# A change to a kernel

A Trainium2 kernel in raw Bass. Each change is traced through the code before it is run; then its result is given, and at the end why.

## The inputs

From the reference program:

~~~python
D_MODEL = 2048
BATCH = 1
SEQ = 256
DEPTH = 2
EPS = 1e-6
LRU_HEADS = 12
LRU_HEAD_DIM = 128
LRU_WIDTH = LRU_HEADS * LRU_HEAD_DIM
CONV_WIDTH = 4
LRU_C = 8.0
DIL_PATTERNS = ((128, 1), (512, 4), (2048, 16))
N_DIL = 3
ATT_HEADS_PER_GROUP = 4
ATT_HEAD_DIM = 128
ATT_HEADS = N_DIL * ATT_HEADS_PER_GROUP
ATT_WIDTH = ATT_HEADS * ATT_HEAD_DIM
ATT_OUT = ATT_HEADS_PER_GROUP * ATT_HEAD_DIM
EVEN_SIZES = (LRU_WIDTH, LRU_WIDTH, ATT_WIDTH, ATT_WIDTH, ATT_WIDTH, ATT_OUT)
EVEN_IN = 2 * LRU_WIDTH + 3 * ATT_WIDTH + ATT_OUT
EVEN_OUT = LRU_WIDTH + ATT_OUT
GLA_HEADS = 4
GLA_DK = 128
GLA_DV = 256
GLA_KW = GLA_HEADS * GLA_DK
GLA_VW = GLA_HEADS * GLA_DV
GLA_RANK = 16
GLA_TAU = 16.0
GLA_CHUNK = 64
SG_GROUPS = 4
SG_GROUP_DIM = 256
SG_WIDTH = SG_GROUPS * SG_GROUP_DIM
SG_CHUNK = 128
ODD_SIZES = (GLA_KW, GLA_KW, GLA_VW, GLA_RANK, GLA_VW, SG_WIDTH, SG_WIDTH, SG_WIDTH)
ODD_IN = 2 * GLA_KW + 2 * GLA_VW + GLA_RANK + 3 * SG_WIDTH
ODD_OUT = GLA_VW + SG_WIDTH
def setup_inputs(seed=0):
    out = dict(first_inputs(seed))
    for name, value in second_inputs(seed + 1).items():
        if name != "x":
            out[name + "_2"] = value
    return out
def setup_inputs(seed=0):
    import zlib
    import numpy as np
    out = dict(_drawn_inputs(seed))
    spreads = {}
    factors = {'hgrn_norm_g_2': 8.0, 'gdn_norm_g_2': 8.0, 'nsa_cmp_pos_2': 6.089}
    for name, (base, spread) in spreads.items():
        noise = np.random.default_rng([zlib.crc32(name.encode()), seed]).standard_normal(out[name].shape)
        drawn = base * np.exp(spread * noise) if base else spread * noise
        out[name] = __import__('jax').numpy.asarray(drawn.astype(out[name].dtype))
    for name, factor in factors.items():
        out[name] = (out[name] * factor).astype(out[name].dtype)
    return out
~~~

## The kernel

This version passes the check below. Parts that the changes do not touch are left out, as marked.

~~~python
from contextlib import ExitStack
import numpy as np
import concourse.bass as bass
from concourse import mybir
F32 = mybir.dt.float32
F32R = mybir.dt.float32r
I32 = mybir.dt.int32
ALU = mybir.AluOpType
ACT = mybir.ActivationFunctionType
AX = mybir.AxisListType
MUL, ADD, SUB, MAX, MIN = ALU.mult, ALU.add, ALU.subtract, ALU.max, ALU.min
D = 2048
# ... lines 13 to 49 left out
def constants():
# ... lines 51 to 53 left out
    for level in range(7):
        h = 1 << level
        parts.append((s // (2 * h) == t // (2 * h)) & (s // h != t // h))
    parts.append(np.full((128, 1), EPS))
    parts.append(np.full((128, 8), -0.5))
    return np.concatenate([np.asarray(x, np.float32) for x in parts], axis=1)
def distances():
    out = []
    big = 1e32
    for dil, most in ((1, 128), (4, 512), (16, 2048), (1, 512)):
        for base, n in ((0, 128), (128, 256)):
            d = base + np.arange(128)[:, None] - np.arange(n)[None, :]
            ok = (d >= 0) & (d <= most) & (d % dil == 0)
            out.append(np.where(ok, d, big))
    for keep in (False, True):
        for base in (0, 128):
            d = base + np.arange(128)[:, None] - (16 * np.arange(15)[None, :] + 31)
            v = (d >= 0) if keep else np.where(d >= 0, d, big)
            out += [v, np.zeros((128, 1))]
    return np.concatenate([np.asarray(x, np.float32) for x in out], axis=1)
def bc(ap, shape):
    return ap.to_broadcast(shape)
def inst(ap, i):
    return ap[:, i * 128:(i + 1) * 128]
def halves(ap):
    return ap.rearrange("p (c n) -> p c n", c=2)
def by_tile(ap):
    return ap.rearrange("p (h a t) -> p a h t", h=4, a=2)
def heads(ap):
    return ap.rearrange("p (h t) -> p h t", t=128)
def later(ap, h):
    return ap.rearrange("p (m n) -> p m n", n=2 * h)[:, :, h:2 * h]
def first(ap, h):
    return ap.rearrange("p (m n) -> p m n", n=2 * h)[:, :, 0:h]
def mixed(a, b, h):
    n = a.shape[1]
    return bass.AP(a.tensor, a.offset, [list(a.ap[0]), [2 * h, n // (2 * h)], [b.offset - a.offset + h, 2], [1, h]])
def packed(ap, h):
    return ap.rearrange("p (m n) -> p m n", n=h)
def skew(n, m):
    for t in range(n + m - 1):
        yield [(s, t - s) for s in reversed(range(m)) if 0 <= t - s < n]
class Bank:
    def __init__(self, i, n, t):
        self.i, self.n, self.t = i, n, t
SHARED = {
# ... lines 100 to 111 stand in the diff
class Values:
    def __init__(self, nc, ctx):
        self.nc, self.ctx = nc, ctx
        self.sems = {}
        self.value = {}
        self.banks = {}
        self.counted = False
        self.again()
    def again(self):
        self.n = {}
    def sem(self, name):
        if name not in self.sems:
            self.sems[name] = self.ctx.enter_context(self.nc.semaphore(name))
        return self.sems[name]
    def add(self, name, by, key):
        sem = COUNTED_ON.get(name, name)
        self.n[sem] = self.n.get(sem, 0) + by
        self.value[(name, *key)] = (sem, self.n[sem])
        return sem, self.n[sem]
class Blank:
    def op(self, *args, **kw):
        return self
    activation = tensor_tensor = tensor_scalar = scalar_tensor_tensor = tensor_copy = reciprocal = op
    tensor_reduce = copy_predicated = tensor_tensor_scan = memset = preload_act_table_set = op
    matmul = transpose = dma_start = wait_ge = then_inc = op
def whole(n):
    return -(-n // 128) * 128
class Memory:
    def __init__(self, nc, ctx, a):
        self.nc, self.ctx, self.a = nc, ctx, a
        sb = self.sb
        self.raw = [sb(f"raw{i}", [128, TILE])[:, :] for i in range(NRAW)]
        self.hi = [sb(f"whi{i}", [128, HALF], F32R)[:, :] for i in range(NSPLIT)]
        self.lo = [sb(f"wlo{i}", [128, HALF], F32R)[:, :] for i in range(NSPLIT)]
        self.x = sb("xres", [128, 2, D])
        self.xx = sb("xx", [128, 2, 16, 256], F32R)
        self.xhi, self.xlo = self.xx[:, 0, :, :], self.xx[:, 1, :, :]
        self.cst = sb("cst", [128, whole(C_N)])
        self.col = sb("col", [128, whole(COL_N)])
        self.st = sb("st", [128, 768])
        self.sq = sb("sq", [128, 512])
        self.rb = sb("rb", [128, 256])
        self.banks = [ctx.enter_context(nc.psum_tensor(f"ps{i}", [128, 512], F32))[:, :] for i in range(8)]
        self.ident = self.cst[:, C_ID:C_ID + 128]
# ... lines 156 to 174 left out
    def lev(self, level):
        return self.cst[:, C_LEV + level * 128:C_LEV + (level + 1) * 128]
# ... lines 177 to 215 left out
    def layer3(self, own):
        ar = self.sb("l3", [128, 20864], F32, own)[:, :]
# ... lines 218 to 232 left out
        self.l3_dt = take(1536)
# ... lines 234 to 237 left out
        self.l3_mx = take(1024)
# ... lines 239 to 282 left out
class Lane:
# ... lines 284 to 293 left out
    def wait_ge(self, *event):
        if event not in self.k.value:
            assert not self.k.counted, event
            return
        name, n = self.k.value[event]
        if self.seen.get(name, 0) < n:
            self.seen[name] = n
            self.e.wait_ge(self.k.sem(name), n)
    def up(self, name, *key, frees=()):
        self.last = self.k.add(name, 1, key)
        for b in frees:
            self.k.value["free", b.i, b.n] = self.last
        return self.k.sem(self.last[0]), 1
# ... lines 307 to 317 left out
    def bank(self, *key):
        return self.k.banks[key]
# ... lines 320 to 363 left out
    def heads(self, n):
        if self.placed == n:
            while ("o", 8 * n + 7) not in self.f:
                self.step()
            self.place_heads(n)
# ... lines 369 to 404 left out
            e.dma_start(ov[:, tt, ns], m.x[:, tt, ns]).then_inc(*self.landed("stored", i))
        self.wait_ge("stored", 4)
class Pool(Lane):
    def rsqrt(self, n, *key):
        m = self.m
        self.wait_ge("var", *key)
        self.e.tensor_tensor(m.cell(n, "rs", *key), m.cell(n, "var", *key), m.cst[:, C_HALF:C_HALF + n],
                             ALU.pow).then_inc(*self.up("rstd", *key))
    def load(self, name, out, in_, *events):
        for event in events:
            self.wait_ge(*event)
        self.e.dma_start(out, in_).then_inc(*self.landed("l_" + name))
    def headnorm(self, nh, tag):
        for tt in range(2):
            self.rsqrt(nh, tag, tt)
    def layer1(self):
        m, a = self.m, self.m.a
        self.wait_ge("const_in")
        self.rsqrt(2, "x0")
        self.load("wa", m.l1_vt[:, 0, :], a["ev_wa"])
        self.load("wi", m.l1_vt[:, 1, :], a["ev_wi"])
        self.load("dm", m.l1_dm[:, 0:M_N], a["dist"], ("l1_y", 2))
        self.rsqrt(2, "x1")
        self.ends("l1")
    def layer2(self):
        m, a = self.m, self.m.a
        self.wait_all("l1")
        self.load("hn", m.l2_hn[:, :], a["head_norm"])
        self.load("vn", m.l2_vn[:, :], a["v_norm"])
        self.load("ws", m.l2_w[:, :], a["w_s"])
        self.load("wal", m.l2_e[1][0:16, 0:512], a["w_alpha"])
        self.headnorm(4, "gla")
        for tt in range(2):
            self.rsqrt(4, "gate", tt)
        self.load("fn", m.l2_fn, a["final_norm"], ("acc", "od_out", 0, 3), ("turn_lo", "l2_u", 6))
        self.rsqrt(2, "fin")
        self.ends("l2")
    def post_root(self, norm, src, nbs, gpost, loaded):
        self.rsqrt(1, norm, 0)
        for nb in nbs:
            if nb == 3:
                self.rsqrt(1, norm, 1)
            ns = slice(nb * 512, (nb + 1) * 512)
            self.wait_ge("square", norm, 1, nb)
# ... lines 449 to 471 stand in the diff
        self.headnorm(4, "hg1")
        self.post_root("m3", m.l3_m, (2, 3), m.l3_gpost, "l_gbc3")
        self.ends("l3")
    def layer4(self):
        m, a = self.m, self.m.a
        self.wait_all("f0")
        self.load("dm4", m.l4_dm[:, :], a["dist4"])
        self.load("w2", m.l4_w2, a["cmp_w2"])
        for i in range(2):
            self.load(f"w1_0{i}", m.l4_w1[i], a["cmp_w1"][i])
        self.rsqrt(2, "x4")
        for i in range(2):
            self.load(f"w1_1{i}", m.l4_w1[i], a["cmp_w1"][2 + i], ("cmp_h", 0, i, 3))
        self.load("gbc4", m.l4_gpost, a["g_post11"], ("cmp_vc",))
        self.post_root("m4", m.l4_m, (2, 3), m.l4_gpost, "l_gbc4")
        self.ends("l4")
    def ffn(self, layer):
        m, a = self.m, self.m.a
        tag = f"f{layer}"
        self.wait_all("l3" if layer == 0 else "l4")
        self.load("gbc" + tag, m.f_g, a[f"g_post{layer}3"])
        self.rsqrt(2, "x3" if layer == 0 else "x5")
        if layer == 0:
            self.post_root("m" + tag, m.f_m, (3,), m.f_g, "l_gbc" + tag)
        else:
            self.headnorm(1, "m" + tag)
        self.ends(tag)
    def program(self):
        self.layer1()
        self.layer2()
        self.layer3()
        self.ffn(0)
        self.layer4()
        self.ffn(1)
class Scalar(Lane):
    def split(self, i):
        m = self.m
        name, ti, off, w, total = m.pieces[i]
        t = m.tile_of[i]
        if i:
            self.wait_ge(f"raw{t % NRAW}", t)
        if i == 0:
            self.wait_ge("raw_first")
# ... lines 515 to 517 left out
        self.e.activation(m.hi[i % NSPLIT][:, 0:w], m.raw[t % NRAW][:, off:off + w], ACT.Copy).then_inc(*self.up("hi", i))
# ... lines 519 to 528 left out
    def x_hi(self, norm, i, gain):
# ... lines 530 to 532 left out
        for j in range(2):
            c = 2 * i + j
            self.e.activation(m.xhi[:, c, :], b.t[:, j * 256:(j + 1) * 256], ACT.Copy, scale=gain(c)).then_inc(
# ... lines 536 to 590 left out
    def x_hi2(self, norm, i, tt, name):
# ... lines 592 to 594 left out
        for j in range(2):
            c = 2 * i + j
            self.e.activation(m.xhi[:, c, tt * 128:(tt + 1) * 128], b.t[:, j * 128:(j + 1) * 128], ACT.Copy,
# ... lines 598 to 619 left out
    def turn(self, tag, c0, nch, read):
        m, e = self.m, self.e
        for c in range(0, nch, 2):
# ... lines 623 to 625 left out
            e.activation(m.xhi[:, c0 + c:c0 + c + 2, :], halves(b.t), ACT.Copy).then_inc(*self.up("turn_hi", tag, c))
            yield
    def to_lhs(self, tag, src, c, n, *events):
# ... lines 629 to 631 left out
        self.e.activation(m.xhi[:, c:c + n, :], src, ACT.Copy).then_inc(*self.up("lhs_hi", tag, c))
    def evict(self, out, tag, nb, q, scale=None, func=ACT.Copy):
# ... lines 634 to 638 left out
    def out_part(self, tag, part, ks, dst=None, last=False, first=True, norm=None, held=False):
        m, e = self.m, self.e
        for nb in range(2 if held else 4):
            self.proj(len(ks))
            ns = slice(nb * 512, (nb + 1) * 512)
            for tt in range(2):
                xs = (m.x if dst is None else dst)[:, tt, ns]
                if dst is not None and first:
                    self.wait_ge("acc", tag, part, nb)
                    b = self.bank("acc", tag, part, nb, tt)
                    e.activation(xs, b.t, ACT.Copy).then_inc(*self.up("evicted", tag, nb, tt, frees=[b]))
# ... lines 650 to 662 left out
    def decayed(self, tag, g):
        m, e = self.m, self.e
        for now in skew(9, 3):
            for s, it in now:
                h = 1 << max(it - 1, 0)
                if s == 0 and 0 < it < 8:
# ... lines 669 to 671 left out
                    e.activation(m.l3_y[it % 2].rearrange("p (m c n) -> p m c n", c=2, n=h),
                                 mixed(m.l3_s[:, 0:512], m.l3_t[:, 512:1024], h), ACT.Copy).then_inc(
                        *self.up("da_y", tag, it))
                if s == 2 and it in (6, 7):
# ... lines 676 to 678 left out
                    src, dst = heads(b.t), heads(m.l3_c)
                    for j in range(128 // h):
                        ps, ts = slice(j * h, j * h + h), slice((j ^ 1) * h, (j ^ 1) * h + h)
                        e.activation(dst[ps, :, ts], src[ps, :, ts], ACT.Copy).then_inc(
                            *self.up("da_block", tag, it, j, frees=[b] if j + 1 == 128 // h else ()))
                if s == 2 and it == 8:
                    self.wait_ge("da_mm", tag, 8)
                    b = self.bank("da_mm", tag, 8)
                    e.activation(m.l3_hc, b.t, ACT.Copy).then_inc(*self.up("da_cross", tag, frees=[b]))
            yield
        for tt in range(2):
# ... lines 690 to 692 left out
            e.activation(m.l3_ho[:, tt, :], b.t, ACT.Copy).then_inc(*self.up("da_out", tag, tt, frees=[b]))
# ... lines 694 to 752 left out
        R, I, TH = m.l1_r, m.l1_i, m.l1_xa
# ... lines 754 to 796 left out
    def attention1(self):
        m, e = self.m, self.e
        for t in range(8 * 2 + 5):
# ... lines 800 to 804 left out
            if t >= 5 and t % 2 == 1 and (t - 5) // 2 < 8:
# ... lines 806 to 813 left out
                e.activation(pt[:, 0:w], b.t[:, 0:w], ACT.Copy).then_inc(*self.up("l1_moved", it, 0, frees=[b]))
                if n > 4:
                    b = self.bank("l1_pT", it, 1)
                    e.activation(pt[:, 512:n * 128], b.t[:, 0:(n - 4) * 128], ACT.Copy).then_inc(
# ... lines 818 to 860 left out
    def gla_attention(self):
# ... lines 862 to 874 left out
        e.activation(Ac[:, :], b.t, ACT.Copy).then_inc(*self.up("da_cross", "gla", frees=[b]))
        yield
        for tt in range(2):
            for g in range(0, 4, 2):
# ... lines 879 to 881 left out
                e.activation(o[:, tt, g * 256:(g + 2) * 256], b.t, ACT.Copy).then_inc(
# ... lines 883 to 940 left out
        for H in range(2):
# ... lines 942 to 985 left out
    def block_tokens(self, dst, tag, nb, z=None):
# ... lines 987 to 990 left out
        for tt in range(2):
            if z is not None:
                self.wait_ge("conv", 1, z, 3, 3)
            self.evict(dst[:, tt, :], tag, nb, tt, self.m.cell(2, "scale_x2")[:, tt:tt + 1],
                       ACT.Silu if tag == "l3_g" else ACT.Copy)
    def conv(self, H, parts=(0, 1, 2)):
        m, e = self.m, self.e
        for part in parts:
            dst = m.l3_qk[:, 4 * part:4 * part + 4, :] if part < 2 else m.l3_vt
            for c0 in (0, 2):
                for ch in (c0, c0 + 1):
# ... lines 1002 to 1006 left out
                    e.activation(dst[:, ch, :], m.l3_z[:, part * 4 + ch, 0:256], ACT.Copy,
                                 scale=m.c("gdn_conv", part * 8 + H * 4 + ch)).then_inc(*self.up("conv0", H, part, ch))
# ... lines 1009 to 1014 left out
    def silu_part(self, H, part):
# ... lines 1016 to 1018 left out
        self.e.activation(p, p, ACT.Silu).then_inc(*self.up("gd_silu", H, part))
    def gdn(self, H):
        m, e = self.m, self.e
        qk, sm, DT, Tm, Tt, U = m.l3_qk, m.l3_sm, m.l3_dt, m.l3_tm, m.l3_tt, m.l3_mx
# ... lines 1023 to 1027 left out
        if H == 0:
# ... lines 1029 to 1031 left out
            e.activation(bsv, b.t[:, 0:128].rearrange("p (a n) -> p a n", a=2)[:, :, 0:16], ACT.Copy).then_inc(
# ... lines 1033 to 1045 left out
        for hh in range(0, 4, 2):
            yield
        if H == 0:
            yield
            self.wait_ge("small_sum")
            b = self.bank("small_sum")
            e.activation(sm[:, :, 24:32], b.t[:, 0:16].rearrange("p (a n) -> p a n", a=2), ACT.Copy).then_inc(
                *self.up("small", 5, frees=[b]))
            yield
        for now in skew(4, 3):
            for s, g in now:
                dst = DT[:, (g % 3) * 512:(g % 3) * 512 + 512]
                if s == 0:
                    x2 = qk[:, 2 * g:2 * g + 2, :].rearrange("p c n -> p (c n)")
                    self.wait_ge("gd_silu", H, g // 2)
                    if g >= 3:
                        self.wait_ge("gd_unit", H, g - 3)
                    e.activation(dst, x2, ACT.Square).then_inc(*self.up("gd_sq", H, g))
                if s == 2:
                    self.wait_ge("gd_ss", H, g)
                    b = self.bank("gd_ss", H, g)
                    e.activation(dst, b.t, ACT.Ln, bias=m.cst[:, C_EPS:C_EPS + 1]).then_inc(
                        *self.up("gd_ln", H, g, frees=[b]))
                    self.wait_ge("gd_ln", H, g)
                    e.activation(dst, dst, ACT.Exp, scale=-0.5).then_inc(*self.up("gd_root", H, g))
            yield
        for now in skew(4, 3):
            yield
        self.wait_ge("gd_kb", H, 3)
        e.activation(DT, DT, ACT.Exp).then_inc(*self.up("gd_decay", H))
        yield
        for now in skew(8, 2):
            yield
        yield
        for g in range(2):
            self.wait_ge("gd_tT", H, g)
            b = self.bank("gd_tT", H, g)
            e.activation(Tm[:, g * 512:(g + 1) * 512], b.t, ACT.Copy).then_inc(*self.up("gd_tm", H, 0, g, frees=[b]))
        for level in range(1, 7):
            yield
            w = 1 << level
            if level == 1:
                self.wait_ge("gd_tm", H, 0, 1)
            else:
# ... lines 1090 to 1098 stand in the diff
        b = self.bank("gd_u0", H)
        e.activation(U[:, 0:512], b.t, ACT.Copy).then_inc(*self.up("gd_u", H, 0, frees=[b]))
        yield
        yield
        self.wait_ge("gd_u1", H)
        b = self.bank("gd_u1", H)
        e.activation(U[:, 512:1024], b.t, ACT.Copy).then_inc(*self.up("gd_u", H, 1, frees=[b]))
        self.f.add("mid")
        yield
        for tt in range(2):
            self.wait_ge("gd_o", H, tt)
            b = self.bank("gd_o", H, tt)
            e.activation(m.l3_vb[:, tt, :], b.t, ACT.Copy).then_inc(*self.up("gd_out", H, tt, frees=[b]))
        yield from self.headnorm(f"gd{H}", m.l3_vb, 4, 128, DT, ("gd_out", H, 1))
        self.ends(f"gd{H}")
    def hgrn_gates(self, g):
        f = self.m.l3_f[g]
        self.wait_ge("scaled", "l3_f", g, 1)
        self.e.activation(f, f, ACT.Sigmoid).then_inc(*self.up("hg_sig", g))
    def hgrn(self, g):
        m, e = self.m, self.e
        if g == 0:
            self.hgrn_gates(0)
        yield
        yield
        yield from self.decayed(f"hg{g}", g)
        yield
        yield from self.headnorm(f"hg{g}", m.l3_ho, 4, 128, m.l3_hsq, ("da_out", f"hg{g}", 1))
        if g == 0:
            self.hgrn_gates(1)
        self.ends(f"hg{g}")
        if g:
            yield from self.turn("l3_o1", 4, 4, lambda c: ("acc", "l3_v", 1))
    def layer4(self):
        m, e = self.m, self.e
        for tag, dst in (("l4_vs", m.l4_vs), ("l4_vw", m.l4_vw)):
            self.proj(4)
            if tag == "l4_vs":
                self.wait_all("f0")
                self.wait_ge("rstd", "x4")
            for tt in range(2):
                self.evict(dst[:, tt, :], tag, 0, tt, m.cell(2, "rs", "x4")[:, tt:tt + 1])
            if tag == "l4_vs":
                self.proj(4)
# ... lines 1143 to 1152 left out
        e.activation(m.l4_gl[:, :, :], b.t[:, 0:128].rearrange("p (a n) -> p a n", a=2)[:, :, 0:48], ACT.Copy).then_inc(
# ... lines 1154 to 1162 left out
        for n in range(4):
            self.heads(n)
# ... lines 1165 to 1175 left out
    def compress(self):
        m, e = self.m, self.e
        for which in range(2):
# ... lines 1179 to 1189 left out
            if which == 0:
                e.activation(m.l4_kcm[:, 0:60], b.t[:, 0:60], ACT.Copy).then_inc(*self.up("cmp_kc", frees=[b]))
            else:
                self.wait_ge("l4_zero")
                e.activation(m.l4_vcm[0:15, :], b.t[0:15, :], ACT.Copy).then_inc(*self.up("cmp_vc", frees=[b]))
    def attention4(self):
        m, e = self.m, self.e
        for t in range(32 * 2 + 5):
            if t >= 6 and t % 2 == 0 and (t - 6) // 2 < 32:
# ... lines 1199 to 1202 left out
                e.activation(m.l4_q[:, h, qt * 128:(qt + 1) * 128], b.t[:, 0:128], ACT.Copy).then_inc(
                    *self.up("l4_o", it, frees=[b]))
                self.f.add(("o", it))
            if t >= 5 and t % 2 == 1 and (t - 5) // 2 < 32:
# ... lines 1207 to 1214 left out
                e.activation(pt[:, 0:w], b.t[:, 0:w], ACT.Copy).then_inc(*self.up("l4_moved", it, 0, frees=[b]))
                b = self.bank("l4_pT", it, 1)
                e.activation(pt[0:15, 512:640], b.t[0:15, 0:128], ACT.Copy).then_inc(*self.up("l4_moved", it, 1, frees=[b]))
# ... lines 1218 to 1230 left out
    def turned(self, tag, i, nb, half):
        m = self.m
        yield
        for tt in range(2):
# ... lines 1235 to 1238 left out
            self.e.activation(m.f_hh[:, 4 * i:4 * i + 4, tt * 128:(tt + 1) * 128], b.t.rearrange("p (c n) -> p c n", c=4),
                              ACT.Copy).then_inc(*self.up("f_hi", tag, nb, tt))
            yield
    def ffn(self, layer):
# ... lines 1243 to 1246 left out
        for half, blocks in enumerate((range(0, 6), range(6, 11))):
# ... lines 1248 to 1261 left out
            for nb in range(4):
# ... lines 1263 to 1267 left out
                for tt in range(2):
                    ms = m.f_m[:, tt, nb * 512:(nb + 1) * 512]
                    b = self.bank("acc", "down" + tag, half, nb, tt)
                    if half == 0:
                        e.activation(ms, b.t, ACT.Copy).then_inc(*self.up("f_m0", tag, nb, tt, frees=[b]))
# ... lines 1273 to 1289 left out
class Vector(Lane):
# ... lines 1291 to 1471 left out
    def evict(self, out, tag, nb, q, scale=None):
# ... lines 1473 to 1476 left out
        r = bc(m.rb[:, :].unsqueeze(1), [128, 2, 256])
# ... lines 1478 to 1488 left out
    def evict_pair(self, out, tag, nb, q, scale=None):
# ... lines 1490 to 1497 left out
        r = bc(m.rb[:, :].unsqueeze(1), [128, 2, 256])
# ... lines 1499 to 1548 left out
    def headnorm(self, tag, o, nh, dv, gb, gate, sq, *events):
# ... lines 1550 to 1558 left out
        for tt in range(2):
# ... lines 1560 to 1562 left out
            e.tensor_tensor(oo, oo, bc(r.unsqueeze(2), [128, nh, dv]), MUL).then_inc(*self.up("hn", tag, tt, 0))
# ... lines 1564 to 1568 left out
            g = gb if gb.shape[1] == n else bc(gb.unsqueeze(1), [128, nh, dv])
# ... lines 1570 to 1575 left out
    def gated_norm(self, tag, o, gb, n, sq):
# ... lines 1577 to 1580 left out
        for tt in range(2):
            g4 = gate[:, tt, :].rearrange("p (h e) -> p h e", h=4)
            e.tensor_tensor(g4, g4, bc(gb.unsqueeze(1), [128, 4, 128]), MUL).then_inc(*self.up("hn", tag, tt))
# ... lines 1584 to 1589 left out
        for tt in range(2):
# ... lines 1591 to 1593 left out
            for h in range(4):
                hs = slice(h * 128, (h + 1) * 128)
                t = e.scalar_tensor_tensor(out=gate[:, tt, hs], in0=o[:, tt, hs], scalar=r[:, h:h + 1], in1=gate[:, tt, hs],
# ... lines 1597 to 1600 left out
    def decayed(self, tag, g):
        m, e = self.m, self.e
        S, T, C, At = m.l3_s, m.l3_t, m.l3_c, m.l3_ha
        ident, strict = (m.cst[:, c:c + 128] for c in (C_ID, C_TRI - 1))
        four = lambda ap: bc(ap.unsqueeze(1), [128, 4, 128])
        D, at = m.l3_d, 0
        for now in skew(9, 3):
            for s, it in now[::-1]:
                if s == 0 and it > 1:
# ... lines 1610 to 1620 left out
                    e.tensor_tensor(a, a, bc(pair[:, i, 1:2], [128, n, w]), MUL)
                    e.tensor_tensor(b, b, bc(pair[:, j, 0:1], [128, n, w]), MUL).then_inc(*self.up("da_up", tag, it))
                if s == 2 and it == 0:
                    self.wait_ge("da_mm", tag, 0, 1)
                    b0, b1 = (self.bank("da_mm", tag, 0, tt) for tt in range(2))
                    e.tensor_tensor(heads(At[:, 0:512]), heads(b0.t), four(ident), MUL).then_inc(
                        *self.up("da_diag", tag, frees=[b0]))
                    e.copy_predicated(heads(C), four(ident.bitcast(I32)), heads(b1.t)).then_inc(
                        *self.up("da_put", tag, 0, frees=[b1]))
                if s == 2 and 0 < it < 6:
# ... lines 1631 to 1633 left out
                    e.copy_predicated(heads(C), four(m.lev(it - 1).bitcast(I32)), heads(b.t)).then_inc(
                        *self.up("da_put", tag, it, frees=[b]))
                if s == 2 and it == 8:
                    self.wait_ge("da_diag", tag)
                    self.wait_ge("da_block", tag, 7, 1)
                    e.copy_predicated(heads(At[:, 0:512]), four(strict.bitcast(I32)), heads(C)).then_inc(
# ... lines 1640 to 1642 left out
                    e.tensor_tensor(heads(At[:, 512:1024]), heads(b.t), four(m.tri), MUL).then_inc(
# ... lines 1644 to 1721 left out
        R, I, TH, xa, xc, ga = m.l1_r, m.l1_i, m.l1_xa, m.l1_xa, m.l1_xc, m.l1_ga
# ... lines 1723 to 1841 left out
    def gla_attention(self):
# ... lines 1843 to 1848 left out
        e.tensor_tensor(chunks(x0)[:, :, 1:4, :], chunks(b)[:, :, 1:4, :], bc(chunks(b)[:, :, 0:3, 63:64], [128, 4, 3, 64]),
# ... lines 1850 to 1852 left out
        ref = bc(B[:, :, 63:64], [128, 8, 64])
# ... lines 1854 to 1867 left out
        for n in range(2):
            for g in range(2):
# ... lines 1870 to 1877 left out
                e.copy_predicated(At[:, g * 512:(g + 1) * 512].rearrange("p (i t) -> p i t", i=4)[:, :, ts],
                                  bc(mask.bitcast(I32).unsqueeze(1), [128, 4, 128 - 64 * n]),
                                  bk.t.rearrange("p (i t) -> p i t", i=4)[:, :, ts]).then_inc(
                    *self.up("da_put", "gla", n, g, frees=[bk]))
            if n == 0:
                B = pairs(b, 128)
                ref = bc(B[:, :, 127:128], [128, 4, 128])
# ... lines 1885 to 1895 left out
    def gla(self):
# ... lines 1897 to 1917 left out
        for h in range(4):
            hs = slice(h * 256, (h + 1) * 256)
            e.tensor_tensor_scan(b[:, hs], at[:, hs], at[:, hs], 0.0, ADD, ALU.bypass).then_inc(*self.up("gla", "cum", h))
# ... lines 1921 to 1930 left out
        e.tensor_tensor(W4, W4, bc(m.tri.unsqueeze(1), [128, 4, 128]), MUL).then_inc(*self.up("gate_w"))
        for tt in range(2):
# ... lines 1933 to 1940 left out
            e.tensor_tensor(z, z, bc(mu.unsqueeze(2), [128, 4, 256]), SUB).then_inc(*self.up("gate_mu", tt, 2))
            yield
        for tt in range(2):
# ... lines 1944 to 1950 left out
            e.tensor_tensor(z, z, bc(m.cell(4, "rs", "gate", tt).unsqueeze(2), [128, 4, 256]), MUL).then_inc(
# ... lines 1952 to 1993 left out
        for H in range(2):
# ... lines 1995 to 2052 left out
    def conv(self, H, parts=(0, 1, 2)):
        m, e = self.m, self.e
        for part in parts:
            dst = m.l3_qk[:, 4 * part:4 * part + 4, :] if part < 2 else m.l3_vt
            for c0 in (0, 2):
                for j in range(1, 4):
                    for ch in (c0, c0 + 1):
                        d = dst[:, ch, :]
                        if j == 1:
                            self.wait_ge("conv0", H, part, ch)
# ... lines 2063 to 2072 left out
    def start_inverse(self, H, tt):
# ... lines 2074 to 2076 left out
        self.wait_ge("gd_prod", H, 3)
        e.tensor_tensor(T, L4[:, :, tt * 2, :], bc(m.lev(0).unsqueeze(1), [128, 4, 128]), MUL).then_inc(
            *self.up("gd_t0", H, tt, 0))
        self.wait_ge("gd_t0", H, tt, 0)
        e.tensor_tensor(T, bc(m.ident.unsqueeze(1), [128, 4, 128]), T, SUB).then_inc(*self.up("gd_t0", H, tt, 1))
    def gdn(self, H):
        m, e = self.m, self.e
        qk, sm, DT, LT, AT, kb, vb, Mx = m.l3_qk, m.l3_sm, m.l3_dt, m.l3_lt, m.l3_at, m.l3_kb, m.l3_vb, m.l3_mx
        Tm, Tt = m.l3_tm, m.l3_tt
# ... lines 2086 to 2090 left out
        if H == 0:
# ... lines 2092 to 2097 left out
            e.tensor_tensor(ld, bsv[:, :, 0:8], bc(m.c("dt_bias", 0, 8).unsqueeze(1), [128, 2, 8]), ADD).then_inc(
# ... lines 2099 to 2103 left out
        for hh in range(0, 4, 2):
# ... lines 2105 to 2107 left out
            for i in range(2):
                for tt in range(2):
                    h = hh + i
                    e.tensor_scalar(vb[:, tt, h * 128:(h + 1) * 128], bk.t[:, (i * 2 + tt) * 128:(i * 2 + tt + 1) * 128],
                                    sm[:, tt, 8 + hd + h:9 + hd + h], None, MUL).then_inc(
                        *self.up("gd_vb", H, h, tt, frees=[bk] if i and tt else ()))
        if H == 0:
# ... lines 2115 to 2117 left out
            e.tensor_tensor(ld, ld, bc(m.cell(8, "ea").unsqueeze(1), [128, 2, 8]), MUL).then_inc(*self.up("small_v", "mul"))
# ... lines 2119 to 2122 left out
        for now in skew(4, 3):
            for s, g in now:
                if s == 2:
                    x2 = qk[:, 2 * g:2 * g + 2, :].rearrange("p c n -> p (c n)")
                    self.wait_ge("gd_root", H, g)
                    e.scalar_tensor_tensor(out=x2, in0=x2, scalar=SQ if g < 2 else 1.0,
                                           in1=DT[:, (g % 3) * 512:(g % 3) * 512 + 512], op0=MUL, op1=MUL).then_inc(
                        *self.up("gd_unit", H, g))
            yield
        for now in skew(4, 3):
            for s, h in now:
                if s == 0:
                    w = (h % 2) * 512
                    lb_, bb_ = Mx[:, w:w + 256], Mx[:, w + 256:w + 512]
                    self.wait_ge("small", 5)
                    if h >= 2:
                        self.wait_ge("gd_spread", H, h - 2)
                    e.tensor_copy(lb_.rearrange("p (a n) -> p a n", a=2), bc(sm[:, :, 24 + hd + h:25 + hd + h], [128, 2, 128]))
                    e.tensor_copy(bb_.rearrange("p (a n) -> p a n", a=2),
                                  bc(sm[:, :, 8 + hd + h:9 + hd + h], [128, 2, 128])).then_inc(*self.up("gd_bcast", H, h))
                if s == 2:
                    d = h * 384
                    bk = self.bank("gd_spread", H, h)
                    self.wait_ge("gd_spread", H, h)
                    self.wait_ge("small", 5)
                    self.wait_ge("gd_unit", H, 3)
                    e.tensor_scalar(DT[:, d:d + 256], bk.t[:, 0:256], sm[:, 0, 24 + hd + h:25 + hd + h], 0.0, SUB, MIN)
                    e.tensor_scalar(DT[:, d + 256:d + 384], bk.t[:, 128:256], sm[:, 1, 24 + hd + h:25 + hd + h], 0.0, SUB,
                                    MIN)
                    e.tensor_tensor(kb[:, h * 256:(h + 1) * 256], qk[:, 4 + h, :], bk.t[:, 256:512], MUL).then_inc(
                        *self.up("gd_kb", H, h, frees=[bk]))
            yield
        yield
        self.wait_ge("gd_decay", H)
        d4 = DT.rearrange("p (h b t) -> p h b t", h=4, b=3)
        for bi in (0, 2):
            e.tensor_tensor(d4[:, :, bi, :], d4[:, :, bi, :], bc(m.tri.unsqueeze(1), [128, 4, 128]), MUL).then_inc(
                *self.up("gd_tri", H, bi))
        self.wait_ge("gd_tri", H, 2)
        for now in skew(8, 2):
            for s, i in now:
                if s == 1:
                    h, w = i % 4, i // 4
                    bk = self.bank("gd_prods", H, i)
                    self.wait_ge("gd_prods", H, i)
                    e.tensor_tensor((LT if w == 0 else AT)[:, h * 384:h * 384 + 384], bk.t[:, 0:384],
                                    DT[:, h * 384:h * 384 + 384], MUL).then_inc(*self.up("gd_prod", H, i, frees=[bk]))
                    if i in (4, 6):
                        self.start_inverse(H, (i - 4) // 2)
                    if i == 7:
                        b = self.bank("gd_lT", H)
                        self.wait_ge("gd_lT", H)
                        e.tensor_tensor(Mx[:, 512:1024].rearrange("p (h t) -> p h t", h=4),
                                        b.t.rearrange("p (h t) -> p h t", h=4),
                                        LT.rearrange("p (h b t) -> p h b t", h=4, b=3)[:, :, 0, :], ADD).then_inc(
                            *self.up("gd_l2", H, frees=[b]))
            yield
        yield
# ... lines 2181 to 2186 stand in the diff
            bk = self.bank("gd_newm", H, level)
            if level == 1:
                self.wait_ge("gd_tm", H, 0, 1)
            self.wait_ge("gd_newm", H, level)
            if level < 6:
                T, P = mixed(Tm[:, a], Tt[:, b], w), two(bk.t)
            else:
                T, P = later(Tt[:, b], w), later(bk.t, w)
            e.tensor_tensor(T, T, P, SUB).then_inc(*self.up("gd_tn", H, level, frees=[bk]))
            bk = self.bank("gd_new", H, level)
            self.wait_ge("gd_new", H, level)
            if level < 6:
                T, P = mixed(Tm[:, b], Tt[:, a], w), two(bk.t)
            else:
                T, P = later(Tt[:, a], w), later(bk.t, w)
            e.tensor_tensor(T, T, P, SUB).then_inc(*self.up("gd_tt", H, level, frees=[bk]))
        yield
        yield
        bk = self.bank("gd_lu", H)
        self.wait_ge("gd_lu", H)
        e.tensor_tensor(vb[:, 1, :], vb[:, 1, :], bk.t, SUB).then_inc(*self.up("gd_v1", H, frees=[bk]))
        yield
        self.f.add("mid")
        yield
        yield from self.gated_norm(f"gd{H}", vb, m.l3_gn[:, 128:256], 2 + H, DT)
        self.ends(f"gd{H}")
    def hgrn(self, g):
        m, e = self.m, self.e
        f, F = m.l3_f[g], m.l3_d
        tiles = lambda ap: ap.rearrange("p (a h t) -> p a h t", a=2, h=4)
        lb, oml = m.cell(8, "lb_b"), m.cell(8, "lb_o")
        tag = f"hg{g}"
        before = "gd1" if g == 0 else "hg0"
        self.wait_ge("hg_sig", g)
        self.wait_ge("lb", 4)
        self.wait_ge("end", "act", before)
        self.wait_ge("end", "pe", before)
        self.wait_ge("l3_o", 0 if g else 3, 1)
        for h in range(4):
            hh = g * 4 + h
            e.tensor_scalar(tiles(F)[:, :, h, :],
                            f[:, h * 256:(h + 1) * 256].rearrange("p (a t) -> p a t", a=2), oml[:, hh:hh + 1],
                            lb[:, hh:hh + 1], MUL, ADD).then_inc(*self.up("hg", g, "f", h))
        yield
# ... lines 2231 to 2241 left out
    def layer4(self):
# ... lines 2243 to 2265 left out
        for n in range(4):
            self.heads(n)
# ... lines 2268 to 2279 left out
    def compress(self):
# ... lines 2281 to 2285 left out
        for which, src, tag in ((0, m.l4_kc, "l4_kc"), (1, m.l4_vc, "l4_vc")):
# ... lines 2287 to 2290 left out
            for g in range(4):
                s3 = src[:, g, :].rearrange("p (j l) -> p j l", l=16)
                for half in range(2):
                    e.tensor_tensor(r4[:, g, :, half * 16:half * 16 + 16], s3[:, half:half + 15, :],
                                    bc(pos[:, half * 16:half * 16 + 16].unsqueeze(1), [128, 15, 16]), ADD).then_inc(
# ... lines 2296 to 2300 left out
    def attention4(self):
        m, e = self.m, self.e
        dm = m.l4_dm
        for t in range(32 * 2 + 5):
            if t >= 6 and t % 2 == 0 and (t - 6) // 2 < 32:
                self.f.add(("o", (t - 6) // 2))
            if t >= 1 and t % 2 == 1 and (t - 1) // 2 < 32:
# ... lines 2308 to 2319 left out
                e.scalar_tensor_tensor(out=s3, in0=bc(dm[:, mo:mo + nk].unsqueeze(1), [128, 2, nk]), scalar=-SLOPE2[h],
# ... lines 2321 to 2352 left out
    def turned(self, tag, i, nb):
        m = self.m
        yield
        for tt in range(2):
            hs = m.f_hh[:, 4 * i:4 * i + 4, tt * 128:(tt + 1) * 128]
            b = self.bank("f_T", tag, nb, tt)
            self.wait_ge("f_hi", tag, nb, tt)
            self.e.tensor_tensor(m.f_hl[:, 4 * i:4 * i + 4, tt * 128:(tt + 1) * 128],
                                 b.t.rearrange("p (c n) -> p c n", c=4), hs.bitcast(F32), SUB).then_inc(
# ... lines 2362 to 2404 left out
class Tensor(Lane):
# ... lines 2406 to 2418 left out
    def mm(self, out, l, r, start=True, stop=True):
        return self.e.matmul(out, l, r, start=start, stop=stop, skip_group_check=True)
# ... lines 2421 to 2433 left out
        self.mm(b[tt].t, a, wh, start=first, stop=False)
        self.mm(b[tt].t, a, wl, start=False, stop=False)
        return self.mm(b[tt].t, c, wh, start=False, stop=last)
# ... lines 2437 to 2652 left out
    def decayed(self, tag, g):
        m = self.m
        S, T, q, v, C, At = m.l3_s, m.l3_t, m.l3_q[g], m.l3_v[g], m.l3_c, m.l3_ha
        hs = lambda h: slice(h * 128, (h + 1) * 128)
        for now in skew(9, 3):
            for s, it in now:
                if s == 1 and it == 0:
                    self.wait_ge("da_up", tag, 1)
                    for tt in range(2):
                        b = self.take("ps", "da_mm", tag, 0, tt)
                        for h in range(4):
                            t = self.mm(b.t[:, hs(h)], inst(S, 4 * tt + h), inst(q, 2 * h + tt), start=h == 0)
                        t.then_inc(*self.up("da_mm", tag, 0, tt))
                if s == 1 and 0 < it < 8:
                    b = self.take("ps", "da_mm", tag, it)
                    self.wait_ge("da_y", tag, it)
                    for h in range(4):
                        t = self.mm(b.t[:, hs(h)], inst(m.l3_y[it % 2], h), mixed(inst(S, 4 + h), inst(T, h), 1 << (it - 1)),
                                    start=h == 0)
                    t.then_inc(*self.up("da_mm", tag, it))
                if s == 1 and it == 8:
                    b = self.take("ps", "da_mm", tag, 8)
                    self.wait_ge("da_up", tag, 8)
                    for h in range(4):
                        t = self.mm(b.t[:, hs(h)], inst(S, h), inst(T, 4 + h), start=h == 0)
                    t.then_inc(*self.up("da_mm", tag, 8))
                if s == 2 and it == 8:
                    b = self.take("ps", "da_ct", tag)
                    self.wait_ge("da_block", tag, 7, 1)
                    for h in range(4):
                        t = self.e.transpose(b.t[:, hs(h)], inst(C, h), m.ident)
# ... lines 2684 to 2686 left out
        for tt in range(2):
# ... lines 2688 to 2691 left out
            for h in range(4):
                t = self.mm(b.t[:, hs(h)], inst(At, 4 * tt + h), v[:, tt, hs(h)], start=h == 0, stop=tt == 0)
                if tt:
                    t = self.mm(b.t[:, hs(h)], inst(m.l3_hc, h), v[:, 0, hs(h)], start=False)
# ... lines 2696 to 2813 left out
    def gla_attention(self):
# ... lines 2815 to 2818 left out
        for n, (l, r) in enumerate(((x1, x0), (x2, x2), (x0, x0))):
            yield
            self.wait_ge("gla_mul", n)
            for g in range(0, 8 if n < 2 else 4, 4):
                bk = self.take("ps", "da_mm", "gla", n, g)
                for i in range(4):
                    x, y = (g + i, g + i) if n < 2 else (2 * (g + i), 2 * (g + i) + 1)
                    t = self.mm(bk.t[:, i * 128:(i + 1) * 128], inst(l, x), inst(r, y), start=i == 0)
# ... lines 2827 to 2831 left out
        for tt in range(2):
            for g in range(0, 4, 2):
                bk = self.take("ps", "da_o", "gla", tt, g)
                for i in range(2):
                    hd = g + i
                    out = bk.t[:, i * 256:(i + 1) * 256]
                    t = self.mm(out, inst(At, hd * 2 + tt), v[:, tt, hd * 256:(hd + 1) * 256], start=i == 0, stop=tt == 0)
                    if tt == 1:
                        t = self.mm(out, inst(Ac, hd), v[:, 0, hd * 256:(hd + 1) * 256], start=False)
# ... lines 2841 to 2886 left out
        for H in range(2):
# ... lines 2888 to 2925 left out
    def conv(self, H, parts=(0, 1, 2)):
# ... lines 2927 to 2932 left out
    def gdn(self, H):
        m, tr = self.m, self.e.transpose
        qk, sm, LT, AT, kb, vb, Mx, Tm, Tt = (m.l3_qk, m.l3_sm, m.l3_lt, m.l3_at, m.l3_kb, m.l3_vb, m.l3_mx, m.l3_tm,
                                              m.l3_tt)
        hs = lambda h: slice(h * 128, (h + 1) * 128)
# ... lines 2938 to 2945 left out
        for hh in range(0, 4, 2):
            bk = self.take("ps", "gd_vT", H, hh)
            self.wait_ge("gd_silu", H, 2)
# ... lines 2949 to 2960 left out
            self.mm(bk.t[:, 8:16], m.tri, sm[:, 1, 0:8], start=False).then_inc(*self.up("small_sum"))
            yield
        for now in skew(4, 3):
            for s, g in now:
                if s == 1:
                    bk = self.take("ps", "gd_ss", H, g)
                    self.wait_ge("gd_sq", H, g)
                    self.mm(bk.t, m.one, m.l3_dt[:, (g % 3) * 512:(g % 3) * 512 + 512]).then_inc(*self.up("gd_ss", H, g))
            yield
        for now in skew(4, 3):
            for s, h in now:
                if s == 1:
                    w = (h % 2) * 512
                    lb_, bb_ = Mx[:, w:w + 256], Mx[:, w + 256:w + 512]
                    bk = self.take("ps", "gd_spread", H, h)
                    self.wait_ge("gd_bcast", H, h)
                    for i, of in enumerate((lb_, bb_)):
                        for tt in range(2):
                            t = tr(bk.t[:, i * 256 + tt * 128:i * 256 + tt * 128 + 128], of[:, hs(tt)], m.ident)
                    t.then_inc(*self.up("gd_spread", H, h))
            yield
        yield
        for now in skew(8, 2):
            for s, i in now:
                if s == 0:
                    h, w = i % 4, i // 4
                    kT = qk[:, 4 + h, :]
                    rhs = kb[:, h * 256:(h + 1) * 256] if w == 0 else qk[:, h, :]
                    bk = self.take("ps", "gd_prods", H, i)
                    self.wait_ge("gd_kb", H, 3)
                    self.mm(bk.t[:, 0:256], kT[:, 0:128], rhs)
                    self.mm(bk.t[:, 256:384], kT[:, 128:256], rhs[:, 128:256], start=False).then_inc(
                        *self.up("gd_prods", H, i))
                    if i == 6:
                        bk = self.take("ps", "gd_lT", H)
                        self.wait_ge("gd_prod", H, 3)
                        for h in range(4):
                            t = tr(bk.t[:, hs(h)], LT[:, h * 384 + 256:h * 384 + 384], m.ident)
                        t.then_inc(*self.up("gd_lT", H))
            yield
        for g in range(2):
            bk = self.take("ps", "gd_tT", H, g)
            self.wait_ge("gd_t0", H, 1, 1)
            for i in range(4):
# ... lines 3005 to 3023 stand in the diff
                t = self.mm(bk.t[:, hs(h)], inst(Two, h), inst(Mx, h), start=h == 0)
            t.then_inc(*self.up("gd_newm", H, level))
            bk = self.take("ps", "gd_new", H, level)
            for h in range(4):
                t = self.mm(bk.t[:, hs(h)], inst(Mx, h), inst(Two, h), start=h == 0)
            t.then_inc(*self.up("gd_new", H, level))
            yield
        bk = self.take("ps", "gd_u0", H)
        self.wait_ge("gd_tt", H, 6)
        for h in range(4):
            t = self.mm(bk.t[:, hs(h)], inst(Tt, h), vb[:, 0, hs(h)], start=h == 0)
        t.then_inc(*self.up("gd_u0", H))
        yield
        bk = self.take("ps", "gd_lu", H)
        self.wait_ge("gd_u", H, 0)
        for h in range(4):
            t = self.mm(bk.t[:, hs(h)], LT[:, h * 384 + 128:h * 384 + 256], Mx[:, hs(h)], start=h == 0)
        t.then_inc(*self.up("gd_lu", H))
        yield
        bk = self.take("ps", "gd_u1", H)
        self.wait_ge("gd_v1", H)
        for h in range(4):
            t = self.mm(bk.t[:, hs(h)], inst(Tt, 4 + h), vb[:, 1, hs(h)], start=h == 0)
        t.then_inc(*self.up("gd_u1", H))
        yield
        for tt in range(2):
            bk = self.take("ps", "gd_o", H, tt)
            self.wait_ge("gd_u", H, 1)
            for h in range(4):
                d = h * 384
                if tt == 0:
                    t = self.mm(bk.t[:, hs(h)], AT[:, d:d + 128], Mx[:, hs(h)], start=h == 0)
                else:
                    self.mm(bk.t[:, hs(h)], AT[:, d + 128:d + 256], Mx[:, hs(h)], start=h == 0, stop=False)
                    t = self.mm(bk.t[:, hs(h)], AT[:, d + 256:d + 384], Mx[:, 512 + h * 128:640 + h * 128], start=False)
            t.then_inc(*self.up("gd_o", H, tt))
        self.f.add("mid")
        yield
        for i in range(6):
            yield
        self.ends(f"gd{H}")
    def hgrn(self, g):
        m = self.m
# ... lines 3067 to 3105 left out
        for which in range(2):
# ... lines 3107 to 3339 left out
~~~

## The check

Each version is built for the chip and then run in the instruction-level simulator with its race detector on. The run must end, and the outputs must be finite and agree with the reference within bounds. A version can fail by a data race, a semaphore race, a deadlock, NaN or inf, wrong values, a read of memory that it has not written, or a refusal by the build. The simulator fills memory that was never written with NaN and refuses most reads of bytes that still belong to an earlier tile.

## Change 1, to the kernel above

~~~diff
--- before.py
+++ after.py
@@ -100,12 +100,12 @@
     "lru_act": ("l1_r", "l1_i", "l1_tanh", "l1_ln", "l1_a", "l1_root", "lam_exp", "lam_ln", "l1_exp"),
     "gates_act": ("l2_gelu_u", "l2_gelu_v", "l2_silu_g", "gla_gate", "gd_gate", "hg_gate", "hg_sig", "gla_exp", "gla_ln",
                   "hg_ln", "lb_exp"),
-    "gdn_act": ("gd_mix", "gd_decay", "gd_ln", "gd_mx", "gd_out", "gd_root", "gd_silu", "gd_sq", "gd_tm", "gd_u", "conv0"),
+    "gdn_act": ("gd_mix", "gd_decay", "gd_ln", "gd_out", "gd_root", "gd_silu", "gd_sq", "gd_tm", "gd_u", "conv0"),
     "copied_act": ("l2_al", "l3_small", "l4_small", "l4_gl", "cmp_kc", "cmp_silu", "cmp_vc", "small"),
     "head_squares": ("hn_sq", "gate_sq"),
     "lru_dve": ("l1_conv", "l1_half", "l1_iu", "l1_neg", "l1_scan", "l1_u", "l1_y", "l1_zero", "lam", "lb"),
     "gate_dve": ("gate_mu", "gate_u", "gate_v", "gate_w", "gate_y"),
-    "gdn_dve": ("gd_bcast", "gd_kb", "gd_l2", "gd_prod", "gd_t0", "gd_tn", "gd_tri", "gd_tt", "gd_unit", "gd_v1", "gd_vb"),
+    "gdn_dve": ("gd_bcast", "gd_kb", "gd_l2", "gd_mx", "gd_prod", "gd_t0", "gd_tn", "gd_tri", "gd_tt", "gd_unit", "gd_v1", "gd_vb"),
     "gdn_pe": ("gd_lm", "gd_lu", "gd_lT", "gd_new", "gd_newm", "gd_o", "gd_prods", "gd_spread", "gd_ss", "gd_tT", "gd_u0", "gd_u1", "gd_vT"),
 }
 COUNTED_ON = {name: sem for sem, names in SHARED.items() for name in names}
@@ -449,23 +449,12 @@
             self.wait_ge(loaded)
             self.e.tensor_tensor(src[:, 1, ns], src[:, 1, ns], gpost[:, ns], MUL).then_inc(
                 *self.up("gain_pool", norm, nb, 1))
-    def inverse_masks(self, H):
-        m = self.m
-        for level in range(1, 7):
-            if level == 1:
-                self.wait_ge("gd_l2", H)
-            else:
-                self.wait_ge("gd_lm", H, level - 1)
-            self.e.tensor_tensor(heads(m.l3_dt[:, 0:512]), heads(m.l3_mx[:, 512:1024]),
-                                 bc(m.lev(level).unsqueeze(1), [128, 4, 128]), MUL).then_inc(*self.up("gd_mask", H, level))
     def layer3(self):
         m, a = self.m, self.m.a
         self.wait_all("l2")
         self.load("gn", m.l3_gn, a["gn3"])
         self.rsqrt(2, "x2")
-        self.inverse_masks(0)
         self.headnorm(4, "gd0")
-        self.inverse_masks(1)
         self.headnorm(4, "gd1")
         self.headnorm(4, "hg0")
         self.load("gbc3", m.l3_gpost, a["g_post01"], ("turn_lo", "l3_o3", 2))
@@ -1090,9 +1079,6 @@
                 self.wait_ge("gd_tt", H, level - 1)
             e.activation(DT[:, 512:1024].rearrange("p (m c n) -> p m c n", c=2, n=w), mixed(Tm[:, 512:1024], Tt[:, 0:512], w),
                          ACT.Copy).then_inc(*self.up("gd_mix", H, level))
-            self.wait_ge("gd_lm", H, level)
-            b = self.bank("gd_lm", H, level)
-            e.activation(U[:, 0:512], b.t, ACT.Copy).then_inc(*self.up("gd_mx", H, level, frees=[b]))
             yield
         yield
         self.wait_ge("gd_u0", H)
@@ -2181,6 +2167,10 @@
         a, b = slice(0, 512), slice(512, 1024)
         for level in range(1, 7):
             yield
+            bk = self.bank("gd_lm", H, level)
+            self.wait_ge("gd_lm", H, level)
+            e.tensor_tensor(heads(Mx[:, 0:512]), heads(bk.t), bc(m.lev(level).unsqueeze(1), [128, 4, 128]), MUL).then_inc(
+                *self.up("gd_mx", H, level, frees=[bk]))
             yield
             w = 1 << level
             two = lambda ap: ap.rearrange("p (m c n) -> p m c n", c=2, n=w)
@@ -3005,19 +2995,20 @@
                 t = tr(bk.t[:, hs(i)], inst(Tt, g * 4 + i), m.ident)
             t.then_inc(*self.up("gd_tT", H, g))
         yield
-        LM, Two = m.l3_dt[:, 0:512], m.l3_dt[:, 512:1024]
+        LL, Two = Mx[:, 512:1024], m.l3_dt[:, 512:1024]
         for level in range(1, 7):
             w = 1 << level
             bk = self.take("ps", "gd_lm", H, level)
-            self.wait_ge("gd_mask", H, level)
+            self.wait_ge("gd_l2", H)
             if level == 1:
                 self.wait_ge("gd_tm", H, 0, 1)
             else:
                 self.wait_ge("gd_tn", H, level - 1)
             for h in range(4):
-                t = self.mm(bk.t[:, hs(h)], inst(LM, h), mixed(inst(Tm, h), inst(Tt, 4 + h), w), start=h == 0)
+                t = self.mm(bk.t[:, hs(h)], inst(LL, h), mixed(inst(Tm, h), inst(Tt, 4 + h), w), start=h == 0)
             t.then_inc(*self.up("gd_lm", H, level))
             yield
+            self.wait_ge("gd_mix", H, level)
             self.wait_ge("gd_mx", H, level)
             bk = self.take("ps", "gd_newm", H, level)
             for h in range(4):
~~~

### Trace

1. Hunks in order.
 - `SHARED`: `gd_mx` moves from `gdn_act` to `gdn_dve`.
 - Pool: `inverse_masks` and its two calls go, and with them the writes of `l3_dt[:, 0:512]`, the event `gd_mask`, and Pool's waits on `gd_l2` and `gd_lm`.
 - Scalar `gdn`: the wait on `gd_lm` and the copy of its bank to `U[:, 0:512]` go.
 - Vector `gdn`: a masked multiply goes from bank `gd_lm` to `Mx[:, 0:512]`, signalling `gd_mx` and freeing the bank.
 - Tensor `gdn`: the stationary operand becomes `LL = Mx[:, 512:1024]`; the wait on `gd_mask` becomes one on `gd_l2`; a wait on `gd_mix` is added before `gd_newm`.

2. `SHARED` hunk: does one engine alone increment each shared count? `gd_mx` is now signalled only by Vector's `self.up("gd_mx", H, level, ...)`, and the printed signals of `gdn_dve` (`gd_tn`, `gd_tt`, `gd_l2`, `gd_prod`) are Vector's. Per level Vector raises the count by three: for a count n after `gd_l2`, level 1 gives `gd_mx` n+1, `gd_tn` n+2, `gd_tt` n+3; level 6 gives n+16, n+17, n+18. The Trainium skill's PSUM page calls the VectorE queue strict FIFO, so these values are reached in order. `gdn_act` loses six counts per `H`, and `add` recomputes every value from the same table. Closed.

3. Algebra: is masking after the product the same as masking before? Before: out = (mask∘LL)ᵀ·B; after: mask∘(LLᵀ·B), with B = `mixed(inst(Tm, h), inst(Tt, 4 + h), w)`. `mixed` takes columns 0:w of each 2w group from `Tm` and w:2w from `Tt`.
 - Level 1, w=2: `start_inverse` leaves T = I − lev(0)·L, which is nonzero only inside 2×2 diagonal blocks. `Tm` is its transpose, so B is block diagonal with blocks of 2.
 - `lev(1)` uses `h = 1 << level` = 2: it is constant over 2×2 blocks and symmetric. Block (i,j) of LLᵀB is LLᵀ_ij·B_jj, so a block-constant mask commutes with B. Equal.
 - Level 3, w=8: after level 2 (w=4) the updates fill only blocks of 8, because the masked `Mx` and the block-diagonal `Two` give exact zeros elsewhere. B has blocks of 8 and `lev(3)` blocks of 8. Equal.
 - Level 6, w=64: blocks of 64, one 128 group; the mask keeps the two off-diagonal blocks. Equal.

4. Can the discarded products bring in NaN or inf, which zero times would keep? `LL` is `gd_lT` plus `LT` block 0, and `LT` is `bk.t[:, 0:384] * DT`. `DT` is exp of a value that `tensor_scalar(..., SUB, MIN)` holds at or below 0, so it is at most 1, and blocks 0 and 2 are multiplied by `m.tri`. The entries are products of unit keys and scaled keys. All 128×128 elements per head are written by the `gd_l2` add. Finite values times mask zeros give zeros. Closed.

5. Tensor's first read of `LL`: who wrote `Mx[:, 512:1024]`? Vector's `tensor_tensor(Mx[:, 512:1024]..., ADD)` signals `gd_l2`, and the new `self.wait_ge("gd_l2", H)` precedes the matmul. Does anything overwrite `LL` before level 6 reads it? The next writer is Scalar's `U[:, 512:1024]` after `gd_u1`, behind every level in Tensor's order. For `H` = 1 the `gd_bcast` with h=1 and h=3 precede its `gd_l2`. Operand type: matmuls already read `Mx` as `inst(Mx, h)`, so base and dtype are unchanged.

6. B's freshness in `gd_lm`: level 1 waits `gd_tm, H, 0, 1`; that copy follows `gd_tT`, which waits `gd_t0, H, 1, 1`, so `Tt` is covered as well. Level 4 waits `gd_tn` 3, the update of exactly `mixed(Tm[:, a], Tt[:, b])`. Closed.

7. New Vector write to `Mx[:, 0:512]`: are earlier readers finished?
 - Level 1: the last earlier users are the transposes of `gd_spread` h=2. Vector waited on that event when it consumed the bank.
 - Level 2: `gd_newm` 1 and `gd_new` 1 read `Mx[:, 0:512]`; Vector waits `gd_newm` 1 and `gd_new` 1 before its updates, then `gd_lm` 2.
 - Level 6: the same, through `gd_new` 5.
 - Afterwards Scalar writes `U[:, 0:512]` after `gd_u0`; Tensor issues that after `gd_mx` 6 and `gd_tt` 6. Write after write is ordered.

8. Operand legality: one PSUM input (`heads(bk.t)`), one SBUF input (the broadcast `lev`), and an fp32 SBUF output. The Trainium skill's PSUM page permits at most one PSUM tensor input on VectorE, which holds. `bc(m.lev(0).unsqueeze(1), [128, 4, 128])` is the existing form of the mask. Module function `heads` is called unqualified, so the `Lane.heads` method does not interfere. `bk` is reassigned by `gd_newm` next.

9. Neighbours on Vector: `gd_mx` L is followed by the `gd_newm` L update. That reads `Tm`, `Tt` and a bank and does not read `Mx`. No same-engine read after write goes without a semaphore; Tensor reads `Mx` after `self.wait_ge("gd_mx", H, level)`.

10. `Two` = `l3_dt[:, 512:1024]`: formerly `gd_mx` came from Scalar behind `gd_mix`, so one wait covered both. Now `gd_mx` says nothing of Scalar, but `self.wait_ge("gd_mix", H, level)` is added. Is Scalar's next overwrite safe? Level 2's mix waits `gd_tt` 1, and Vector signalled that after `gd_new` 1, so Tensor's reads are over. Does Vector's `gd_tt` write of `Tm[:, b]`/`Tt[:, a]` follow Scalar's mix read? `gd_new` L follows `gd_mix` L on Tensor. Ordered.

11. First mix against Vector's reads of `DT`: item 5 reads 384:768 and item 6 reads 768:1152, both before `gd_t0` for tile 1, which leads to `gd_tm` and the mix. Item 7 reads 1152:1536, outside 512:1024. No overlap.

12. Bank release: `gd_lm`'s bank is freed by `frees=[bk]` on `gd_mx`, now Vector's event, and `up` records the mapped semaphore. The reader and the releaser are the same instruction. The body of `take` is left out; it is handed a valid event as before.

13. Pool removal: are other events lost? Pool continues with `headnorm(4, "gd0")`, whose `rsqrt` waits `var`. No printed line still waits `gd_mask`. `l3_dt[:, 0:512]` has no reader left in the level loop.

14. Cycle check on segments, counted after the `skew(8, 2)` loop (nine yields in each lane). Tensor: 0 tT, 1 lm1, 2 new1, 3 lm2, 4 new2. Scalar: 1 tm, 2 mix1, 4 mix2. Vector: 2 mx1, 3 tn1/tt1, 4 mx2.
 - Level 1: lm1 → mx1; mix1 and mx1 → new1; new1 → tn1, tt1; tn1 → lm2; tt1 → mix2. No arrow returns.
 - Level 6 ends with tt6 → `gd_u0`.
 - Other work between segments lies in omitted lines; Vector already gates Tensor within a segment (tn1 and lm2 both in segment 3), and mx1 with new1 has the same offset.

15. Weighing: no fault was found. The riskiest new access is Tensor's read of `Two` together with `Mx[:, 0:512]`, now from two engines; the added `self.wait_ge("gd_mix", H, level)` beside the wait on `gd_mx` closes it. The moved mask commutes because each level's operand is block diagonal at the mask's block size. What remains open is the unseen interleaving with projection work. The forecast is a pass.

Verdict before the run: it passes the check (chance of passing: 92 in 100).

### Result

The version passed the check. It also gave the right result on a Trainium2 chip.

## Why change 1 passed

A near version failed with a data race:

~~~text
RaceCondition: Single-core race (core 0)
READ(l3) without proper synchronization with prior op WRITE(l3) which is Activation instruction #619, but this READ is only synchronized with Activation instructions through #618.
Prior Instruction I-19772 : ACT Activation wait:S[gdn_act]>=30 out=[dt.float32@l3_set+9088:[[20864, 128], [1, 512]]] in=[dt.float32@l3_set+13696:[[20864, 128], [4, 128], [514, 2], [1, 2]], 0, 1, 0] func=ActivationFunctionType.Copy  update:S[gdn_act]++1
[cut]
~~~

From that version to this one:

~~~diff
--- before.py
+++ after.py
@@ -3009,4 +3009,5 @@
             t.then_inc(*self.up("gd_lm", H, level))
             yield
+            self.wait_ge("gd_mix", H, level)
             self.wait_ge("gd_mx", H, level)
             bk = self.take("ps", "gd_newm", H, level)
~~~

The change could most easily have broken at `Two = m.l3_dt[:, 512:1024]`. Scalar writes these bytes (`gd_mix`) and Tensor reads them in `gd_newm` and `gd_new`. Before the change Scalar also signalled `gd_mx`, after `gd_mix` in its own order, so `self.wait_ge("gd_mx", H, level)` covered both. Now Vector signals `gd_mx`, which waits only on `gd_lm` and does not cover Scalar's `gd_mix` of that level. The added `self.wait_ge("gd_mix", H, level)` restores that order.

The near version lacks only this line. Its message names an ACT Copy into `l3_set+9088`, 512 wide, whose input pattern `[4, 128], [514, 2], [1, 2]` is `mixed` at w = 2: the level-1 `gd_mix`. A later `READ(l3)` is ordered only through Activation #618, one instruction short of #619. The message does not name the reader; it is likely the level-1 `gd_newm` matmul, the first to use `Two`. The rule comes from the code and the message: a wait on one engine's event does not order another engine's write that the signalling engine has not itself waited for, directly or through a chain of waits.

The arithmetic survives because each level's right operand is block diagonal at the mask's block size, so the mask may follow the product.

The trace in hindsight. The forecast was right. Step 10 decided it: it saw that `gd_mx` "says nothing of Scalar" and closed the gap with the added `gd_mix` wait, which is the line the near version lacks. Step 3 settled the values. Recounted: `gd_mx`, `gd_tn`, `gd_tt` give n+1 to n+3 at level 1 and n+16 to n+18 at level 6; nine trips of `skew(8, 2)`; the segments of step 14. Step 12 rested on the left-out body of `take`, and step 14 left open the interleaving with unseen work; the pass settles both in the simulator, and the chip run gave the right result as well.

To carry over. When an event moves to another engine, list every buffer its old wait covered through the old engine's order, and check that each reader now waits on that buffer's own writer, directly (as with `Two` and `gd_mix` here) or through a chain of waits.
